# A change to a kernel

A Trainium2 kernel in raw Bass. Each change is traced through the code before it is run; then its result is given, and at the end why.

## The inputs

From the reference program:

~~~python
D_MODEL = 1024
BATCH = 1
SEQ = 512
DEPTH = 2
PLE_DIM = 256
EPS = 1e-6
BLOCK = 128
SB_HEADS = 8
SB_DIM = 64
SB_WIDTH = SB_HEADS * SB_DIM
HG_HEADS = 4
HG_DK = 128
HG_DV = 128
HG_QK = HG_HEADS * HG_DK
HG_V = HG_HEADS * HG_DV
HG_CHUNK = 64
AB_SPLITS = [SB_WIDTH] * 3 + [HG_QK] * 2 + [HG_V] * 2
AB_IN = sum(AB_SPLITS)
AB_OUT = SB_WIDTH + HG_V
SW_HEADS = 16
SW_KV_HEADS = 4
SW_DIM = 64
SW_GROUP = SW_HEADS // SW_KV_HEADS
WINDOW = 128
C_IN = (SW_HEADS + 2 * SW_KV_HEADS) * SW_DIM
C_OUT = SW_HEADS * SW_DIM
N_BUCKETS = 32
MAX_DISTANCE = 128
D_FF = 2816
CONV_W = 3
N_EVEN = (DEPTH + 1) // 2
N_ODD = DEPTH // 2
DEPTH_2 = 1
CHUNK = 64
Q_BLOCK = 128
DIFF_HEADS = 8
DIFF_DH = 64
DIFF_W = DIFF_HEADS * 2 * DIFF_DH
CH_HEADS = 8
CH_DH = 64
CH_W = CH_HEADS * CH_DH
CH_LEFT = 8
REL_CLIP = 128
PEER_HEADS = 8
PEER_NKEYS = 128
PEER_NEXP = PEER_NKEYS * PEER_NKEYS
PEER_DKEY = 128
PEER_TOPK = 16
PEER_BLOCK = 128
IN_COLS = sum(IN_SIZES)
_drawn_inputs = setup_inputs
def setup_inputs(seed=0):
    out = dict(first_inputs(seed))
    for name, value in second_inputs(seed + 1).items():
        if name != "x":
            out[name + "_2"] = value
    return out
def setup_inputs(seed=0):
    import zlib
    import numpy as np
    out = dict(_drawn_inputs(seed))
    spreads = {}
    factors = {'mix_norm': 3.307,
     'hg_out_norm': 5.742,
     'q_norm': 8.0,
     'k_norm': 8.0,
     'sinks': 8.0,
     'ffn_norm': 3.113,
     'ffn_conv_b': 3.078,
     'ple_norm': 8.0,
     'norm1_w_2': 6.333,
     'b_gate_2': 8.0,
     'diff_lq1_2': 8.0,
     'diff_lk1_2': 5.402,
     'diff_lq2_2': 4.599,
     'diff_lk2_2': 3.41,
     'diff_subln_w_2': 8.0,
     'chunk_rel_bias_2': 8.0,
     'norm2_w_2': 8.0,
     'peer_wq_2': 6.434,
     'peer_keys_2': 6.447,
     'peer_u_2': 7.09,
     'peer_v_2': 6.433,
     'final_norm_w_2': 2.782}
    for name, (base, spread) in spreads.items():
        noise = np.random.default_rng([zlib.crc32(name.encode()), seed]).standard_normal(out[name].shape)
        drawn = base * np.exp(spread * noise) if base else spread * noise
        out[name] = __import__('jax').numpy.asarray(drawn.astype(out[name].dtype))
    for name, factor in factors.items():
        out[name] = (out[name] * factor).astype(out[name].dtype)
    return out
~~~

## The kernel

This version passes the check below. Parts that the changes do not touch are left out, as marked.

~~~python
import math
from contextlib import ExitStack, contextmanager
import numpy as np
import concourse.bass as bass
import concourse.mybir as mybir
F32 = mybir.dt.float32
F32R = mybir.dt.float32r
U32 = mybir.dt.uint32
I32 = mybir.dt.int32
ACT = mybir.ActivationFunctionType
ALU = mybir.AluOpType
AX = mybir.AxisListType
P = 128
TOKENS = 512
BLOCKS = TOKENS // P
DENSE_BLOCKS = BLOCKS - 1
DENSE = DENSE_BLOCKS * P
# ... lines 18 to 30 left out
BUCKETS, WINDOW, MAX_DISTANCE = 32, 128, 128
# ... lines 32 to 38 left out
NEG = -1e30
CONST_WIDTHS = dict(ident=P, ones=P, neg_tri=P, neg_ones=P, neg_mask=P, strict=P, head_pair=P, iota=P,
                    distance=TOKENS, slopes=DIFF_HEADS, eps=1)
# ... lines 42 to 46 left out
def offsets(widths):
    at, out = 0, {}
    for name, width in widths.items():
# ... lines 50 to 54 left out
def t5_bucket(distance):
    exact = BUCKETS // 2
    large = exact + (np.log(np.maximum(distance, exact) / exact) / math.log(MAX_DISTANCE / exact)
                     * (BUCKETS - exact)).astype(np.int32)
    return np.where(distance < exact, np.maximum(distance, 0), np.minimum(large, BUCKETS - 1))
def constants():
    row, col = np.arange(P)[:, None], np.arange(P)[None, :]
    c = {}
    c["ident"] = row == col
# ... lines 64 to 70 stand in the diff
    y = np.arange(TOKENS)[None, :]
    c["distance"] = np.where((row < 64) & (y >= 448), 1e32, np.abs(row + 384 - y))
    levels = [((row // (2 * m)) == (col // (2 * m))) & (row % (2 * m) < m) & (col % (2 * m) >= m)
              for m in (64, 32, 16, 8, 4, 2, 1)]
    masks = np.concatenate(levels + [row == col], axis=1)
    c["slopes"] = np.broadcast_to(np.exp2(-8.0 * np.arange(1, 9) / DIFF_HEADS), (P, DIFF_HEADS))
    c["eps"] = np.full((P, 1), EPS)
    u = np.arange(2 * WINDOW + P - 1)[None, :]
    distance = 2 * WINDOW - 1 - u
    band = (distance >= 0) & (distance < WINDOW)
    buckets = np.where(row < BUCKETS, (t5_bucket(distance) == row) & band,
                       np.where((row == BUCKETS) & ~band, NEG, 0.0))
    resident = np.concatenate([np.broadcast_to(c[n], (P, w)).astype(np.float32)
                               for n, w in CONST_WIDTHS.items()], axis=1)
    return resident, masks.astype(np.float32), buckets.astype(np.float32)
# ... lines 86 to 88 left out
class Split:
    def __init__(self, memory, tiles, low=None):
        self.memory, self.tiles = memory, tiles
        self.low_memory = cut(memory, tiles * TOKENS, tiles * TOKENS) if low is None else low
# ... lines 93 to 96 left out
    def high(self, n):
        return cut(self.memory, n * TOKENS, TOKENS)
    def low(self, n):
        return cut(self.low_memory, n * TOKENS, TOKENS)
    def __call__(self, n):
        return self.high(n), self.low(n)
def cut(ap, start, size):
    return ap[:, bass.ds(start, size)]
# ... lines 105 to 114 left out
KB = 1024
X_AT = 14 * KB
B_AT = X_AT + 32 * KB
HN_AT = B_AT + 56 * KB
SMALL_AT = HN_AT + 32 * KB
def split_product(k, out, left, right, start, stop):
    for n, (a, b) in enumerate(((0, 0), (1, 0), (0, 1))):
        last = k.nc.tensor.matmul(out, left[a], right[b], start=start and n == 0, stop=stop and n == 2,
                                  skip_group_check=True)
# ... lines 124 to 126 left out
class Core:
    def __init__(self, nc, ctx, dram):
        self.nc, self.ctx, self.dram = nc, ctx, dram
        self.period = None
        self.h = self.sbuf("residual", [P, D_TILES * TOKENS])
# ... lines 132 to 138 left out
        self.banks = ctx.enter_context(nc.psum_tensor("banks", [P, 8, 512], F32))
        self.raw_in = [self.sem(f"weights_raw_in_{i}") for i in range(RING)]
        self.high_made = self.sem("weights_high_made")
        self.weights_ready = [self.sem(f"weights_split_{i}") for i in range(RING)]
        self.weights_used = [self.sem(f"weights_used_{i}") for i in range(RING)]
        self.meetings = self.sem("meetings")
        self.held = self.sem("held")
        self.filled = self.sem("dense_filled")
        self.freed = {"vector": self.sem("dense_freed_vector"), "scalar": self.sem("dense_freed_scalar")}
        self.x_high, self.x_low, self.squared, self.summed, self.inverted = (
            self.sem(s) for s in ("operand_high", "operand_low", "squared", "squares_summed", "norm_inverted"))
# ... lines 150 to 156 left out
    def scope(self, at=None):
        before = self.pointer
        if at is not None:
            self.pointer = at
        yield
        self.pointer = before
    def take(self, columns, dtype=F32):
        self.named += 1
        at = self.arena + self.pointer
        self.pointer += (4 * columns + 31) // 32 * 32
        return self.nc.alloc_sbuf_tensor_at(f"memory_{self.named}", [P, columns], dtype, offset=at)[:, :]
    def take_split(self, tiles):
        return Split(self.take(2 * tiles * TOKENS, F32R), tiles)
    def reserve(self, name, count):
        before = self.counts.get(name, 0)
        self.counts[name] = before + count
        return before
    def sem(self, name):
        if self.period is None:
            return self.ctx.enter_context(self.nc.semaphore(name))
        self.period_sems.append(self.period.enter_context(self.nc.semaphore(name)))
        return self.period_sems[-1]
# ... lines 179 to 182 left out
    def sem_from_one(self, name):
        self.from_one.append(self.sem(name))
        return self.from_one[-1]
    def plan(self, periods):
        stages, before = [], []
# ... lines 188 to 200 left out
    def opening(cleared, from_one):
        def tensor(pe):
            for sem in cleared:
                pe.sem_clear(sem)
            for sem in from_one:
                pe.sem_inc(sem, 1)
        return tensor
    def const(self, name):
        at, width = CONST_AT[name]
        return self.consts[:, at:at + width]
    def column(self, name, index=None):
        at, width = COLUMN_AT[name]
# ... lines 213 to 216 left out
        at = place * 2 * SLOT + n * P
# ... lines 218 to 241 left out
        self.memory = k.banks[:, index, :]
        self.before = k.users.get(index)
# ... lines 244 to 258 left out
        self.memory, self.before, self.free = k.banks[:, index, :], k.users.get(index), free
# ... lines 260 to 264 left out
    def __init__(self, k, memory, tiles, low=None):
# ... lines 266 to 279 left out
        begun, last = split_product(k, bank.memory, weight(k, pe, first + kk), operand(kk), kk == 0, kk == ktiles - 1)
# ... lines 281 to 283 left out
class Norm:
    def __init__(self, k, gain, memory, common, by_token=False):
        self.k, self.gain, self.memory, self.by_token = k, gain, memory, by_token
# ... lines 287 to 297 left out
    def scalar_tile(self, act, n):
        k = self.k
        h = cut(k.h, n * 512, 512)
        k.nc.scalar.activation(self.out.high(n), h, ACT.Copy, scale=k.column(self.gain, n)).then_inc(k.x_high, 1)
# ... lines 302 to 316 left out
    def tensor_sums(self, pe):
# ... lines 318 to 320 left out
        k.nc.tensor.matmul(self.sum_bank.memory, k.const("ones"), self.total, start=True,
                           stop=True).then_inc(k.filled, 1)
        if self.by_token:
            self.token_bank.await_free(pe)
            for b in range(BLOCKS):
                mm = k.nc.tensor.matmul(self.token_bank.memory[:, b:b + 1], self.total[:, b * P:(b + 1) * P],
                                        k.const("ones")[:, 0:1], start=True, stop=True, skip_group_check=True)
            mm.then_inc(k.filled, 1)
    def scalar_root(self, act):
        k = self.k
        self.sum_bank.await_filled(act)
        k.nc.scalar.activation(self.deviation, self.sum_bank.memory, ACT.Sqrt, bias=k.const("eps"),
                               scale=1.0 / D_MODEL).then_inc(k.freed["scalar"], 1)
        if self.by_token:
            self.token_bank.await_filled(act)
            k.nc.scalar.activation(self.token_deviation, self.token_bank.memory[:, 0:BLOCKS], ACT.Sqrt,
                                   bias=k.const("eps"), scale=1.0 / D_MODEL).then_inc(k.freed["scalar"], 1)
# ... lines 338 to 345 left out
class Common:
    def __init__(self, k):
# ... lines 348 to 350 left out
        with k.scope(at=SMALL_AT):
# ... lines 352 to 358 left out
def first_norm(k, normed, await_columns, await_input, await_consts):
    normed.begin()
    with k.scope(at=B_AT):
# ... lines 362 to 364 left out
    def scalar(act):
# ... lines 366 to 368 left out
        for n in range(D_TILES):
            await_input(act, n)
            a.activation(normed.out.high(n), tile(n), ACT.Copy, scale=k.column(normed.gain, n)).then_inc(k.x_high, 1)
# ... lines 372 to 388 left out
def normed_heads(k, normed, tiles, evacuate, parts, width, value_of, meet=False):
# ... lines 390 to 398 left out
    def tensor(pe):
# ... lines 400 to 404 left out
        for part in range(parts):
            for k0 in range(0, D_TILES, group):
# ... lines 407 to 410 left out
                for b in range(BLOCKS):
                    if k0 == 0:
                        value_banks[part][b].await_free(pe)
                    for kk in range(k0, k0 + group):
                        begun, mm = split_product(
# ... lines 416 to 419 left out
                    if k0 + group == D_TILES:
                        mm.then_inc(k.filled, 1)
# ... lines 422 to 426 left out
    def scalar(act):
        normed.scalar_root(act)
        for part in range(parts):
            for b in range(BLOCKS):
                value_banks[part][b].await_filled(act)
                k.nc.scalar.activation(value_of(part, b), value_banks[part][b].memory[:, 0:width], ACT.Copy,
# ... lines 433 to 457 left out
def feed_forward(k, layer, common, normed, after_norm):
    act_in = Operand(k, k.take(2 * FF_TILES * TOKENS, F32R), FF_TILES)
# ... lines 460 to 519 left out
    def scalar(act):
# ... lines 521 to 533 left out
        def high(s):
            act.wait_ge(multiplied, pairs_before + s + 1)
            a.activation(act_in.high(s), banks[s][1].memory, ACT.Copy).then_inc(k.x_high, 1)
# ... lines 537 to 545 left out
def layer_embedding(k, layer, common, normed, after_norm):
    source = common.embedding
    split = Operand(k, k.take(2 * PLE_TILES * TOKENS, F32R), PLE_TILES)
    scaled, gated, mixed = (k.lasting("ple_" + s) for s in ("scaled", "gated", "mixed"))
    before = layer * D_TILES
# ... lines 551 to 591 left out
    def scalar(act):
        a = k.nc.scalar
        act.wait_ge(common.embedding_in, 16 * (layer + 1))
        for n in range(PLE_TILES):
            a.activation(split.high(n), cut(source, n * 512, 512), ACT.Copy).then_inc(k.x_high, 1)
# ... lines 597 to 610 left out
class BiasRows:
    STORES = 2
    def __init__(self, k):
        self.k = k
        with k.scope(at=X_AT + 16 * KB):
            self.buckets, self.rows = k.take(BUCKET_ROWS), k.take(BUCKET_ROWS)
            self.table, self.chunk_rows = k.take(2 * REL_CLIP + 1), k.take(TOKENS + P - 1)
        self.loaded, self.built, self.written = (k.lasting("bias_" + s) for s in ("loaded", "built", "written"))
    def reserve(self):
        self.bank = Bank(self.k, "vector")
# ... lines 621 to 631 left out
    def vector(self, dve):
        k, v, chunk_rows, table = self.k, self.k.nc.vector, self.chunk_rows, self.table
        flat = TOKENS - 1 - REL_CLIP
# ... lines 635 to 637 left out
        v.tensor_scalar(chunk_rows[:, flat:], table[:, 0:TOKENS + P - 1 - flat], -1.0, None,
# ... lines 639 to 642 left out
    def store(self, act, n):
        k = self.k
        if n == 0:
            act.wait_ge(self.built, 2)
            rows, heads, width, to = self.chunk_rows, CH_HEADS, TOKENS + P - 1, k.dram["chunk_rows"]
# ... lines 648 to 657 left out
def opening_layer(k, common, hn, after_norm):
    LEVELS, PERIOD, STICK_AT, LAST = 7, 8, 9, 40
    BANDS = (0, 1, 3, 2)
    BAND_AT, BAND_SIZE = {0: 0, 1: 512, 3: 896, 2: 1024}, {j: TOKENS - P * j for j in range(BLOCKS)}
# ... lines 662 to 667 left out
        return [k.take(512, dtype) for _ in range(count)]
    with k.scope(at=X_AT):
        values_b, values_a = units(BLOCKS), units(BLOCKS)
        part, softplus, behind_0, behind_1, odd_queries = (k.take(n) for n in (1280, 1280, 256, 128, 512))
    with k.scope(at=B_AT):
        queries_a, keys_a, queries_b, keep, decay, forget = (units(4) for _ in range(6))
        k_turned, to_end, from_start, states = units(4)
    gathered, gated, squares, silu_gate = k_turned, to_end, from_start, decay
    difference, scores = forget[0:2], forget[2:4]
# ... lines 677 to 682 stand in the diff
    zero, one, inverse, share, lower, rest, chunk_decay, sums, factor = (columns(4) for _ in range(9))
    class Mixed(Operand):
        def high(self, n):
            return (stick_high if n % 2 else head_high)[n // 2]
        def low(self, n):
            return (stick_low if n % 2 else head_low)[n // 2]
    mixed = Mixed(k, stick_high[0], D_TILES, stick_low[0])
    (lower_made, sigmoids, adjusted, logged_f, scanned, silu_q, cleared,
     subtracted, exped, parts, crossed, merged, turned_k, k_copied, decayed, updated, states_made, attended, squared,
     sized, rooted, inverted_o, gathered_up, turned_out, gated_up, silu_g) = (k.sem("head_" + s) for s in (
# ... lines 693 to 695 left out
    (scored, absolute, exp_neg, log1p, summed, exponents, weighted, applied, half_high, half_low) = (
        k.sem("stick_" + s) for s in ("scored", "absolute", "exp_neg", "log1p", "softplus", "exponents", "weights",
                                      "applied", "half_high", "half_low"))
    behind_made, halves_cleared = k.sem("stick_behind"), k.sem("stick_halves_cleared")
    masks_in = k.sem("level_masks_in")
# ... lines 701 to 721 left out
    def stick_at(t):
        h, v = divmod(t - STICK_AT, 4)
# ... lines 724 to 752 left out
    def band_bank(j):
        at = BAND_AT[j]
        return cut(stick_banks[at // 512].memory, at % 512, BAND_SIZE[j])
# ... lines 756 to 764 left out
    def tensor(pe):
        mm = k.nc.tensor.matmul
# ... lines 767 to 813 left out
        def cross(kind, i, level):
            bank = await_cross_bank(use_of[kind, i, level])
            if kind == "level":
# ... lines 817 to 823 left out
                for c in range(BLOCKS):
                    t = slice(c * P, (c + 1) * P)
                    last = mm(bank[:, t], left[:, t], right[:, t], start=True, stop=True)
                last.then_inc(crossed, 1)
            elif kind == "turn":
                pe.wait_ge(decayed, 2 * i + 1)
                for c in range(BLOCKS - 1):
                    t = slice(c * P, (c + 1) * P)
                    last = k.nc.tensor.transpose(bank[:, t], to_end[:, t], k.const("ident"))
                last.then_inc(turned_k, 1)
            else:
# ... lines 835 to 837 left out
                for c in range(BLOCKS - 1):
                    t = slice(c * P, (c + 1) * P)
                    last = mm(bank[:, t], k_turned[:, t], cut(values_b[c], i * P, P), start=True, stop=True)
                last.then_inc(updated, 1)
        def attend(i):
# ... lines 843 to 849 left out
            for c in range(BLOCKS):
                t = slice(c * P, (c + 1) * P)
                last = mm(out_bank.memory[:, t], scores[i % 2][:, t], cut(values_b[c], i * P, P), start=True,
                          stop=c == 0, skip_group_check=True)
                if c:
                    last = mm(out_bank.memory[:, t], from_start[:, t], cut(states, (c - 1) * P, P), start=False,
                              stop=True, skip_group_check=True)
            last.then_inc(attended, 1)
        def turn_out(i):
            pe.wait_ge(gathered_up, i + 1)
            for c in range(BLOCKS):
                t = slice(c * P, (c + 1) * P)
                last = k.nc.tensor.transpose(out_bank.memory[:, t], gathered[:, t], k.const("ident"))
            last.then_inc(turned_out, 1)
        def stick_scores(h):
            pair = h // 2
# ... lines 866 to 871 stand in the diff
                dense[3 * pair - 1].await_read(pe)
            if h == 0:
                for bank in stick_banks:
                    bank.await_free(pe)
            elif h % 2:
                pe.wait_ge(half_low, pair + 1)
            else:
                pe.wait_ge(k.x_low, mixed.made_before + 2 * pair)
            pe.wait_ge(weighted, 3 * h)
# ... lines 881 to 887 stand in the diff
        def stick_triangles(h):
            pe.wait_ge(summed, 3 * h + 3)
            for j in BANDS:
                mm(band_bank(j), k.const("neg_tri"), band(softplus, j), start=False, stop=j == 3,
                   skip_group_check=True)
        def stick_ones(h):
            pe.wait_ge(behind_made, 3 * h + 3)
            for j in (0, 1, 2):
                last = mm(cut(band_bank(j), P, P), k.const("neg_ones"), cut(band(softplus, j + 1), 0, P), start=False,
                          stop=j == 2, skip_group_check=True)
                if j < 2:
                    last = mm(cut(band_bank(j), 2 * P, (2 - j) * P), k.const("neg_ones"), behind_1 if j else behind_0,
                              start=False, stop=True, skip_group_check=True)
                last.then_inc(exponents, 1)
        def stick_apply(h):
# ... lines 903 to 905 left out
            for j in range(BLOCKS):
                last = mm(stick_banks[0].memory[rows_of(h), j * P:TOKENS], cut(values_a[j], h * 64, 64), band(weights, j),
                          start=j == 0, stop=j == BLOCKS - 1, skip_group_check=True)
# ... lines 909 to 945 left out
    def vector(dve):
# ... lines 947 to 968 left out
        def scan(n):
            dve.wait_ge(logged_f, n + 1)
            for c in range(BLOCKS):
                t = slice(c * P, (c + 1) * P)
                v_.tensor_tensor_scan(decay[n][:, t], k.const("ones"), forget[n][:, t], 0.0, ALU.mult,
                                      ALU.add).then_inc(scanned, 1)
        def subtract(i, level):
# ... lines 976 to 987 left out
            meet = before[:, :, m - 1:m].broadcast_to([P, TOKENS // (2 * m), m])
# ... lines 989 to 1147 left out
    def scalar(act):
# ... lines 1149 to 1165 left out
        def copy_k(i):
# ... lines 1167 to 1169 left out
            a.activation(cut(k_turned, 0, 384), cut(cross_banks[use_of["turn", i, 0] % 2].memory, 0, 384),
                         ACT.Copy).then_inc(k_copied, 1)
# ... lines 1172 to 1174 left out
        def root(i):
            act.wait_ge(sized, i + 1)
            a.activation(factor, sums, ACT.Sqrt, bias=k.const("eps"), scale=1.0 / P).then_inc(rooted, 1)
# ... lines 1178 to 1180 left out
        def head_high_part(i):
            act.wait_ge(gated_up, i + 1)
            a.activation(mixed.high(2 * i), gated, ACT.Copy).then_inc(k.x_high, 1)
# ... lines 1184 to 1200 left out
        def stick_high_part(h):
            rows, n = rows_of(h), h // 2
            act.wait_ge(applied, h + 1)
            a.activation(stick_high[n][rows, :], stick_banks[0].memory[rows, :],
                         ACT.Copy).then_inc(k.x_high if h % 2 else half_high, 1)
        def evacuate_values(part, out):
            for b in range(BLOCKS):
                value_banks[part][b].await_filled(act)
                a.activation(out[b], value_banks[part][b].memory, ACT.Copy,
# ... lines 1210 to 1222 left out
            made[4 + n].await_read(act)
            a.activation(queries_b[n], queries_b[n], ACT.Silu).then_inc(silu_q, 1)
        for t in range(LAST + 1):
            active, (h, v) = heads_at(t), stick_at(t)
            for i, u in active:
                if 1 <= u <= LEVELS:
                    exponent(i, u - 1)
                if u == 8:
# ... lines 1231 to 1236 stand in the diff
                stick_softplus(h)
            if v == 1:
                stick_logs(h)
            if v == 2:
                stick_weights(h)
            if v == 3:
                stick_high_part(h)
            for i, u in active:
# ... lines 1245 to 1265 left out
        self.memory, self.at = k.take(count), 0
# ... lines 1267 to 1269 left out
def window_layer(k, common, normed, after_norm):
    STEPS, LAST, PAIRS, BAND = 32, 35, SW_HEADS // 2, 2 * P + 1
    with k.scope(at=X_AT):
# ... lines 1273 to 1276 left out
    with k.scope(at=0):
        probs = [k.take(2 * BAND) for _ in range(3)]
    with k.scope(at=B_AT):
# ... lines 1280 to 1282 left out
    with k.scope(at=B_AT):
# ... lines 1284 to 1286 left out
    with k.scope(at=SMALL_AT + 64):
# ... lines 1288 to 1335 left out
    def tensor(pe):
        mm = k.nc.tensor.matmul
        def square_sums(bank, of):
            return mm(bank, k.const("head_pair"), of, start=True, stop=True)
# ... lines 1340 to 1359 left out
        def score(t):
# ... lines 1361 to 1366 left out
            for f in range(2):
                if t == 0:
                    score_banks[f].await_free(pe)
                    mm(cut(score_banks[f].memory, 2 * P, 1), k.const("ident"), cut(k.const("strict"), 0, 1), start=True,
# ... lines 1371 to 1374 left out
                mm(cut(score_banks[f].memory, 2 * P - width(t), width(t)), normed_q[i % 2][rows, n * P:(n + 1) * P],
# ... lines 1376 to 1383 left out
        def turn_probs(t):
            bank = await_turn_bank(turn_uses["probs", t])
            pe.wait_ge(evened, 2 * t + 2)
            for f in range(2):
                for at in range(0, width(t), P):
                    last = k.nc.tensor.transpose(cut(bank, f * 256 + at, P), cut(buffer(t, f), at, P), k.const("ident"))
# ... lines 1390 to 1394 left out
        def apply(t):
# ... lines 1396 to 1405 left out
            for at in range(0, width(t), P):
                block = n + 1 - (width(t) - at) // P
                for f in range(2):
                    last = mm(bank[64 * f:64 * f + 64, n * P:(n + 1) * P],
                              cut(values, block * 256 + i // 2 * 64, 64), cut(turned[t % 3], f * 256 + at, P),
                              start=at == 0, stop=at + P == width(t), skip_group_check=True)
# ... lines 1412 to 1563 left out
    def scalar(act):
# ... lines 1565 to 1571 left out
        def opening_root(n):
            sums[n].await_filled(act)
            a.activation(first_deviation[n], sums[n].memory, ACT.Sqrt, bias=k.const("eps"),
                         scale=1.0 / 64 if n < 2 else 1.0).then_inc(k.freed["scalar"], 1)
        def opening_value(b):
            value_banks[b].await_filled(act)
            a.activation(cut(values, b * 256, 256), value_banks[b].memory[:, 0:256], ACT.Copy,
                         scale=normed.token_rstd[:, b:b + 1]).then_inc(k.freed["scalar"], 1)
        def copy_keys(j):
            for half in range(2):
# ... lines 1582 to 1584 left out
                a.activation(cut(key_pairs[to, :], at, 512), cut(key_pairs[of, :], at, 512), ACT.Copy).then_inc(keys_copied, 1)
# ... lines 1586 to 1589 left out
        def copy(t):
# ... lines 1591 to 1594 left out
            a.activation(halves(turned[t % 3], t), halves(turn_banks[use % 2].memory, t), ACT.Copy).then_inc(copied, 1)
# ... lines 1596 to 1598 left out
        def root(i):
# ... lines 1600 to 1602 left out
            a.activation(deviation, turn_banks[use % 2].memory, ACT.Sqrt, bias=k.const("eps")).then_inc(rooted, 1)
        def high(i):
            act.wait_ge(attended, 4 * i + 4)
            a.activation(mixed.high(i), out_banks[i % 2].memory, ACT.Copy).then_inc(k.x_high, 1)
# ... lines 1607 to 1643 left out
def branches(k, common, normed, after_norm):
    DIFF_STEPS, STEPS, LAST = 32, 48, 53
    with k.scope(at=X_AT):
# ... lines 1647 to 1654 left out
    with k.scope(at=X_AT):
# ... lines 1656 to 1660 left out
    with k.scope(at=gate_at):
        merged_high = k.take(8 * 512, F32R)
    with k.scope(at=low_at):
        merged = Operand(k, merged_high, 8, k.take(8 * 512, F32R))
    with k.scope(at=SMALL_AT + 64):
# ... lines 1666 to 1714 left out
    last = [(Bank(k, "vector"), Bank(k, None, (gated_c, n + 1)), Bank(k, None, (k.x_low, merged.made_before + n + 1)))
            for n in range(D_TILES)]
# ... lines 1717 to 1728 left out
        at = t // 4 % 2 * 8 + (f * 4 + t % 4 if t < DIFF_STEPS else t % 4 * 2 + f)
# ... lines 1730 to 1734 left out
    def tensor(pe):
        mm = k.nc.tensor.matmul
        def score(t):
            for f in range(2):
# ... lines 1739 to 1748 left out
                mm(score_banks[f].memory[:, 0:(n + 1) * P], queries[rows, tile * 512 + n * P:tile * 512 + (n + 1) * P],
# ... lines 1750 to 1756 left out
        def turn_probs(t, f):
# ... lines 1758 to 1762 left out
            for b in range(t % 4 + 1):
                last_turn = k.nc.tensor.transpose(bank[:, b * P:(b + 1) * P], buffer(t, f)[:, b * P:(b + 1) * P],
                                                  k.const("ident"))
            last_turn.then_inc(turned_up, 1)
        def apply(t, f):
# ... lines 1768 to 1778 left out
            for b in range(n + 1):
# ... lines 1780 to 1783 left out
                applied = mm(out, turned[number % 3][:, b * P:(b + 1) * P], value, start=b == 0, stop=b == n,
                             skip_group_check=True)
            applied.then_inc(attended, 1)
        def turn_out(group):
            bank = await_turn_bank(turn_uses[group])
            pe.wait_ge(gathered_up, group + 1)
            for b in range(BLOCKS):
                last_turn = k.nc.tensor.transpose(bank[:, b * P:(b + 1) * P],
                                                  gathered[group % 2][:, b * P:(b + 1) * P], k.const("ident"))
# ... lines 1793 to 1841 left out
    def vector(dve):
# ... lines 1843 to 1861 left out
        def mask(pair):
            dve.wait_ge(table_in[pair % 2], 16 * (pair // 2 + 1))
            both = cut(table, pair % 2 * 1024, 1024).rearrange("p (h n) -> p h n", h=2)
            v.memset(both[0:64, :, 448:512], -NEG).then_inc(masked, 1)
# ... lines 1866 to 1973 left out
    def scalar(act):
        a = k.nc.scalar
        def make_bias(head):
            if head >= 2:
                act.wait_ge(biased, 8 * (head - 1))
            a.activation(bias[head % 2], k.const("distance"), ACT.Copy,
                         scale=cut(k.const("slopes"), head, 1)).then_inc(bias_made, 1)
        def load_table(pair):
# ... lines 1982 to 1985 left out
            act.dma_start(cut(table, pair % 2 * 1024, 1024).rearrange("p (h n) -> p h n", h=2),
                          skewed(k.dram["chunk_rows"][2 * pair:2 * pair + 2], 2, TOKENS + P - 1, TOKENS)
# ... lines 1988 to 1992 left out
        def copy(t, f):
# ... lines 1994 to 1998 left out
            a.activation(turned[number % 3][:, 0:w], turn_banks[use % 2].memory[:, 0:w], ACT.Copy).then_inc(copied, 1)
# ... lines 2000 to 2006 left out
        def high(group):
            operand, n = (out_d, group) if group < 8 else (out_c, group - 8)
            act.wait_ge(turned_up, turn_uses[group] + 1)
            a.activation(operand.high(n), turn_banks[turn_uses[group] % 2].memory, ACT.Copy,
                         scale=k.column("subln", 0) if group < 8 else 1.0).then_inc(k.x_high, 1)
        def merged_high_tile(n):
            act.wait_ge(merge_made, n + 1)
            a.activation(merged.high(n), last[n][2].memory, ACT.Copy).then_inc(k.x_high, 1)
# ... lines 2015 to 2056 left out
def expert_layer(k, common, normed):
    SLOTS, UNITS = PEER_KEYS // 2, 2 * PEER_KEYS
    BATCH, DEPTH, PORTION, GROUP, GROUPS_KEPT = 4, 4, 32, 4, 3
    batches, per_portion, portions = DENSE // BATCH, PORTION // BATCH, DENSE // PORTION
# ... lines 2061 to 2078 left out
    with k.scope(at=HN_AT):
        hn = Operand(k, k.take(2 * D_TILES * TOKENS, F32R), D_TILES)
    key_table = common.embedding
    with k.scope(at=X_AT):
        scores = [k.take(lists * P), k.take(lists * P)]
        sums = [k.take(PEER_HEADS * TOPK * TOPK) for _ in range(2)]
    with k.scope(at=B_AT):
        queries = k.take(D_TILES * TOKENS)
        turned = k.take(3 * DENSE)
        buffers = [k.take(2 * DENSE) for _ in range(2)]
# ... lines 2089 to 2094 left out
    with k.scope(at=X_AT):
        staging = [k.take(PEER_KEYS * PORTION) for _ in range(2)]
    with k.scope(at=scratch_at):
# ... lines 2098 to 2102 left out
    with k.scope(at=X_AT):
        gates, kept = [k.take(GROUP * DENSE) for _ in range(2)], [k.take(GROUP * DENSE) for _ in range(2)]
        assert k.pointer <= B_AT
    with k.scope(at=scratch_at):
        gates.insert(1, k.take(GROUP * DENSE))
        kept.insert(1, k.take(GROUP * DENSE))
        assert k.pointer <= scratch_at + 16 * KB
    with k.scope(at=B_AT):
        operand = k.take(2 * 4 * DENSE, F32R)
    with k.scope(at=B_AT):
        of_block = [k.take(D_MODEL) for _ in range(BLOCKS)]
    with k.scope(at=HN_AT):
        parts = [k.take(D_MODEL) for _ in range(2 * BLOCKS)]
    with k.scope(at=HN_AT):
        gain_row, results = k.take(D_MODEL), [k.take(D_MODEL) for _ in range(2)]
    with k.scope(at=HN_AT + 16 * KB):
# ... lines 2119 to 2130 left out
    gated = [cut(x, 0, DENSE) for x in common.work[2:4]]
# ... lines 2132 to 2135 left out
    def hn_tile(side, n):
        half = cut(hn.memory, side * D_TILES * TOKENS, D_TILES * TOKENS)
# ... lines 2138 to 2140 left out
    def operand_high(n):
        return cut(operand, n * DENSE, DENSE)
    def operand_low(n):
        return cut(operand, (4 + n) * DENSE, DENSE)
# ... lines 2145 to 2152 left out
    uses, before = [], []
    for i, home in enumerate(homes):
        uses.append(homes[:i + 1].count(home))
        before.append(max([j for j in range(i) if homes[j] == home], default=None))
# ... lines 2157 to 2181 left out
    shares = cut(scratch_bank.memory, 0, DENSE)
# ... lines 2183 to 2185 left out
    tokens = k.banks[:, 6:8, :].rearrange("p b n -> p (b n)")
# ... lines 2187 to 2195 left out
        place, half = unit_place(unit)[0], unit % 2 * D_MODEL
# ... lines 2197 to 2245 left out
        at = slot - first_slot - SLOTS
# ... lines 2247 to 2257 left out
    def tensor(pe):
        mm = k.nc.tensor.matmul
        def score(r, s):
# ... lines 2261 to 2269 left out
            b = ORDER[r]
            half = slice(64 * s, 64 * s + 64)
            for h in range(PEER_HEADS):
                last = mm(score_banks[h // 4].memory[:, h % 4 * P:(h % 4 + 1) * P],
                          queries[half, (b * PEER_HEADS + h) * P:(b * PEER_HEADS + h + 1) * P],
                          key_table[half, h * P:(h + 1) * P], start=True, stop=True, skip_group_check=True)
            last.then_inc(scored, 1)
        def turn_residual():
# ... lines 2278 to 2285 stand in the diff
            for n in range(D_TILES):
                for side in range(2):
                    last = mm(tokens[:, n * P:(n + 1) * P], hn_tile(side, n)[:, DENSE_BLOCKS].bitcast(F32),
                              k.const("ident"), start=side == 0, stop=side == 1, skip_group_check=True)
            last.then_inc(tokens_turned, 1)
        def hidden(n):
            bank = hidden_banks[n]
            bank.await_free(pe)
            unit_begins(pe, n)
            for kk in range(D_TILES):
                if n == 0:
                    hn.await_tile(pe, kk)
                begun, last = split_product(k, by_block(cut(bank.memory, 0, DENSE)),
# ... lines 2299 to 2303 left out
        def turn_choices(r):
# ... lines 2305 to 2308 left out
            for n in range(3):
                last = k.nc.tensor.transpose(score_banks[0].memory[:, n * P:(n + 1) * P], chosen[:, n * P:(n + 1) * P],
                                             k.const("ident"))
            last.then_inc(turned_up, 1)
        def matrix(g):
# ... lines 2314 to 2322 left out
            for t in range(BATCH):
                last = mm(by_key[:, t, :], cut(hots[g % DEPTH], t * P, P), cut(hots[g % DEPTH], (BATCH + t) * P, P),
                          start=True, stop=True, skip_group_check=True)
# ... lines 2326 to 2339 left out
                    score(r, n - SCORE_AT[r])
                if n == TURN_AT[r]:
                    turn_choices(r)
            hidden(n)
            for g in matrix_after.get(n, ()):
                matrix(g)
        for b in range(DENSE_BLOCKS):
            for half in range(2):
# ... lines 2348 to 2356 stand in the diff
                             (2 * place + side) * SLOT + (e % 2 + 1) * D_MODEL] for side in range(2)]
            return split_product(
                k, out_banks[2 * b + half].memory, [x[:, b * P:(b + 1) * P] for x in (operand_high(e % 4), operand_low(e % 4))],
                [w[:, half * 512:(half + 1) * 512] for w in values], False, e == PEER_KEYS - 1)
        for e in range(PEER_KEYS - 2):
            unit_begins(pe, PEER_KEYS + e)
            pe.wait_ge(ready, e + 1)
            for b in range(DENSE_BLOCKS):
# ... lines 2365 to 2379 left out
    def sparse(dve, i):
        v = k.nc.vector
        j = i % DOTS
        row = gathered[homes[i]]
# ... lines 2384 to 2386 left out
        if i < DOTS:
            v.tensor_tensor_reduce(out=row, in0=row, in1=tokens, scale=1.0, scalar=0.0, op0=ALU.mult, op1=ALU.add,
                                   accum_out=cut(hid, j, 1)).then_inc(eaten, 1)
        else:
# ... lines 2391 to 2395 left out
            v.scalar_tensor_tensor(out=tokens, in0=row, scalar=cut(applied, j, 1), in1=tokens if j else residual,
                                   op0=ALU.mult, op1=ALU.add).then_inc(eaten, 1)
    def vector(dve):
# ... lines 2399 to 2413 left out
        def route(r):
# ... lines 2415 to 2425 left out
            def ranked(count, width, values, spare, top, where):
# ... lines 2427 to 2431 left out
                for n in range(count):
                    v.max_index(of(where, n, TOPK)[:, 0:8].bitcast(U32), of(top, n, TOPK)[:, 0:8], of(values, n, width))
# ... lines 2434 to 2438 left out
                for n in range(count):
                    last = v.max_index(of(where, n, TOPK)[:, 8:16].bitcast(U32), of(top, n, TOPK)[:, 8:16],
# ... lines 2441 to 2446 left out
            v.tensor_copy(ranks_row, k.const("iota")[:, 0:TOPK])
# ... lines 2448 to 2483 left out
        def one_hot(g):
# ... lines 2485 to 2487 left out
            v.tensor_tensor(hots[g % DEPTH].rearrange("p (s t n) -> p s t n", s=2, t=BATCH),
                            iota.unsqueeze(1).unsqueeze(1).broadcast_to(both),
                            turned[:, 0:2 * DENSE].rearrange("p (s t) -> p s t", s=2)[
# ... lines 2491 to 2497 left out
        def gate(e):
# ... lines 2499 to 2504 left out
            if group == 0:
                n = PEER_KEYS - GROUP + e
                dve.wait_ge(activated, n + 1)
                hidden_part = cut(buffers[n // 2 % 2], n % 2 * DENSE, DENSE)
            else:
                hidden_part = cut(kept[place], e % GROUP * DENSE, DENSE)
# ... lines 2511 to 2570 left out
    def scalar(act):
        a = k.nc.scalar
        def unit_split(unit):
# ... lines 2574 to 2580 left out
            a.activation(high, raw, ACT.Copy).then_inc(unit_high, 1)
        def copy_scores(r, s):
# ... lines 2583 to 2585 left out
            for n in range(2):
                a.activation(scores[0][:, (2 * s + n) * 512:(2 * s + n + 1) * 512], score_banks[n].memory,
                             ACT.Copy).then_inc(copied, 1)
        def keep_residual():
            act.wait_ge(residual_turned, 1)
            act.wait_ge(k.x_low, hn.made_before + D_TILES)
            for n in range(2):
                a.activation(residual[:, n * 512:(n + 1) * 512], token_banks[n].memory, ACT.Copy).then_inc(residual_kept, 1)
        def activate(n):
# ... lines 2595 to 2598 left out
            a.activation(buffer[:, n % 2 * DENSE:(n % 2 + 1) * DENSE], cut(bank.memory, 0, DENSE),
# ... lines 2600 to 2603 left out
        def empty_choices(r):
            b = ORDER[r]
            act.wait_ge(turned_up, r)
            for n in range(3):
                a.activation(cut(turned, n * DENSE + b * P, P), score_banks[0].memory[:, n * P:(n + 1) * P],
                             ACT.Copy).then_inc(emptied, 1)
        def copy_matrix(g):
# ... lines 2611 to 2616 left out
            a.activation(by_key[:, :, at:at + BATCH],
                         score_banks[g % 2].memory.rearrange("p (n t) -> p n t", t=BATCH),
                         ACT.Copy).then_inc(matrix_copied, 1)
# ... lines 2620 to 2623 left out
        def scale_rows(g):
            act.wait_ge(hot, g + 1)
            for t in range(BATCH):
                row = cut(hots[g % DEPTH], t * P, P)
                a.activation(row, row, ACT.Copy, scale=cut(turned, 2 * DENSE + g * BATCH + t, 1)).then_inc(scaled, 1)
        act.dma_start(key_table, k.dram["peer_keys"]).then_inc(keys_in, 16)
        normed.scalar_root(act)
        for n in range(D_TILES):
            act.wait_ge(normalised, n + 1)
            a.activation(hn_tile(0, n), by_block(common.work[n % 2]), ACT.Copy).then_inc(k.x_high, 1)
# ... lines 2634 to 2641 left out
        for n in range(PEER_KEYS):
            for r in range(1, BLOCKS):
                if n in (SCORE_AT[r], SCORE_AT[r] + 1):
                    copy_scores(r, n - SCORE_AT[r])
                if n == TURN_AT[r]:
                    empty_choices(r)
                    if r == BLOCKS - 1:
                        a.activation(iota, k.const("iota"), ACT.Copy).then_inc(iota_placed, 1)
                        act.wait_ge(emptied, 3 * DENSE_BLOCKS)
                        a.activation(shares, cut(turned, 2 * DENSE, DENSE), ACT.Copy).then_inc(iota_placed, 1)
# ... lines 2652 to 2665 left out
        for e in range(PEER_KEYS):
# ... lines 2667 to 2677 left out
            a.activation(operand_high(e % 4), gated[e % 2], ACT.Copy).then_inc(high_made, 1)
            if e >= 3:
                unit_split(PEER_KEYS + e)
        a.activation(spare[:, 0:1], k.const("eps"), ACT.Sqrt)
        for n, b in enumerate(ORDER):
# ... lines 2683 to 2690 left out
            a.activation(deviation[:, BLOCKS + n:BLOCKS + n + 1], deviation[:, n:n + 1], ACT.Sqrt, bias=k.const("eps"),
# ... lines 2692 to 2767 left out
def program(nc, dram):
    ctx = ExitStack()
    with ctx:
        k = Core(nc, ctx, dram)
        with k.scope(at=0):
            common = Common(k)
        with k.scope(at=X_AT):
            x = k.take(2 * D_TILES * TOKENS, F32R)
        with k.scope(at=HN_AT):
            hn = k.take(2 * D_TILES * TOKENS, F32R)
# ... lines 2778 to 2782 left out
        def layer(i):
            with k.scope(at=B_AT):
                stages = [load_embedding(k, i, common)] + feed_forward(k, i, common, ffn_norm[i], ple_norm[i])
            with k.scope(at=B_AT):
# ... lines 2787 to 2859 left out
def weight_stream(a):
# ... lines 2861 to 2869 left out
    def alternating(gate, mix):
        both = [feature(w, t).reshape(D_TILES, t, P, P) for w, t in ((gate, D_TILES), (mix, PLE_TILES))]
        return np.concatenate(both, axis=1).reshape(-1, P, P)
# ... lines 2873 to 2891 left out
    qd, kd, vd, qc, kc, vc, gd, gc = np.split(w2, np.cumsum([1024] * 3 + [512] * 3 + [1024] * 2)[:-1], axis=1)
    def woven(*parts):
        return np.concatenate([feature(w, t).reshape(-1, t, P, P) for w, t in parts], axis=1).reshape(-1, P, P)
# ... lines 2895 to 2901 left out
    v = np.roll(v, 4, axis=0)
    tiles += [u.reshape(-1, P, P), v.reshape(-1, P, P)]
    stream = np.concatenate(tiles)
    return np.ascontiguousarray(stream.reshape(-1, SLOT_TILES, P, P).transpose(0, 2, 1, 3)).reshape(-1, P, SLOT)
def column_array(a):
    def down(v):
        return v.reshape(-1, P).T
    def rows(v):
        return np.broadcast_to(v.reshape(1, -1), (P, v.size))
# ... lines 2911 to 2916 left out
    c["q_norm"], c["k_norm"] = (np.concatenate([a[n][0]] * 2)[:, None] for n in ("q_norm", "k_norm"))
    c["b_gate"], c["sinks"] = down(a["b_gate_2"][0]), rows(a["sinks"][0])
    c["lambdas"] = rows(np.concatenate([a[n][0] for n in ("diff_lq1_2", "diff_lk1_2", "diff_lq2_2", "diff_lk2_2")]))
    c["rel_bias"] = np.repeat(np.concatenate([a["rel_bias"], np.ones((P - BUCKETS, SW_HEADS), np.float32)]),
                              P // SW_HEADS, axis=1)
    out = np.concatenate([c[n] for n in COLUMN_WIDTHS], axis=1)
    assert out.shape == (P, COLUMN_N)
    return np.ascontiguousarray(out)
def feature_major(x, tiles):
    return np.ascontiguousarray(x.reshape(TOKENS, tiles, P).transpose(2, 1, 0)).reshape(P, tiles * TOKENS)
def host_arrays(a):
    keys = a["peer_keys_2"][0].transpose(1, 3, 0, 2).reshape(P, PEER_HEADS * PEER_KEYS)
    table = np.ascontiguousarray(a["chunk_rel_bias_2"][0][:, ::-1])
    resident, masks, buckets = constants()
    return {"x": feature_major(a["x"][0], D_TILES), "consts": resident, "masks": masks, "buckets": buckets, "columns": column_array(a),
            "weights": weight_stream(a), "final_row": np.ascontiguousarray(np.broadcast_to(a["final_norm_w_2"], (P, D_MODEL))),
            "peer_keys": np.ascontiguousarray(keys),
            "peer_u": np.ascontiguousarray(a["peer_u_2"][0]), "peer_v": np.ascontiguousarray(a["peer_v_2"][0]),
            "p": np.stack([feature_major(a["p"][i, 0], PLE_TILES).reshape(P, PLE_TILES, TOKENS) for i in range(2)]),
            "chunk_table": table}
def build(nc, shapes):
    dram = {n: nc.dram_tensor(f"in_{n}", s, F32, kind="ExternalInput").ap() for n, s in shapes.items()}
# ... lines 2939 to 2953 left out
~~~

## The check

Each version is built for the chip and then run in the instruction-level simulator with its race detector on. The run must end, and the outputs must be finite and agree with the reference within bounds. A version can fail by a data race, a semaphore race, a deadlock, NaN or inf, wrong values, a read of memory that it has not written, or a refusal by the build. The simulator fills memory that was never written with NaN and refuses most reads of bytes that still belong to an earlier tile. The race detector takes semaphore waits and drains, with what follows from them, as order. Queue order serves between TensorE's matmuls and transposes, except in the row-tile case below; on another engine it does not order a compute instruction's write after an earlier compute instruction's read, whatever the distance. It also counts as data races, when nothing orders them, two engines on one PSUM bank and 32-partition quadrant, reads included; two matmuls from different row tiles of one tiling mode into one bank and quadrant; and two Pool instructions in which different Q7 cores both read or both write the same 16 partitions, the cores being counted from each operand's start partition. A wait on an engine's compute instruction covers its earlier compute instructions. Most reads of SBUF or PSUM bytes last written under another tensor's name are refused, padding included.

## Change 1, to the kernel above

~~~diff
--- before.py
+++ after.py
@@ -64,7 +64,7 @@
     c["ones"] = np.ones((P, P))
     c["neg_tri"] = np.where(row >= col, -1.0, 0.0)
     c["neg_ones"] = -np.ones((P, P))
-    c["neg_mask"] = np.where(row >= col, NEG, 0.0)
+    c["neg_mask"] = np.where(row >= col, -2.0 ** 100, 0.0)
     c["strict"] = row < col
     c["head_pair"] = (row // 64) == (col // 64)
     c["iota"] = np.broadcast_to(col, (P, P))
@@ -677,6 +677,9 @@
     q_part, k_part = common.work[0:2], common.work[2:4]
     with k.scope(at=B_AT):
         stick_high, head_low, head_high, stick_low = (units(4, F32R) for _ in range(4))
+    with k.scope(at=B_AT + 48 * KB):
+        exact = {name: k.take(P, F32R) for name in ('ident', 'neg_mask')}
+    exact_made = k.sem("exact_constants")
     masks, weights = common.embedding, part
     with k.scope(at=SMALL_AT + 64):
         columns = Columns(k, 40)
@@ -866,6 +869,7 @@
             queries = odd_queries if h % 2 else queries_a[pair]
             if h == 0:
                 pe.wait_ge(halves_cleared, 1 + SB_HEADS // 2)
+                pe.wait_ge(exact_made, len(exact))
             if pair == 0:
                 made[9].await_read(pe)
             else:
@@ -881,7 +885,7 @@
             for j in BANDS:
                 mm(band_bank(j), keys_a[pair][:, j * P:(j + 1) * P], queries[:, j * P:TOKENS],
                    start=j != 3, stop=False, skip_group_check=True)
-                last = mm(cut(band_bank(j), 0, P), k.const("ident"), k.const("neg_mask"), start=False, stop=True,
+                last = mm(cut(band_bank(j), 0, P), exact["ident"], exact["neg_mask"], start=False, stop=True,
                           skip_group_check=True)
                 if j != 1:
                     last.then_inc(scored, 1)
@@ -1231,6 +1235,9 @@
                     end_exponents(i)
                 if u == 9:
                     copy_k(i)
+            if t == STICK_AT - 2:
+                for name, tile in exact.items():
+                    a.activation(tile, k.const(name), ACT.Copy).then_inc(exact_made, 1)
             if t == STICK_AT:
                 rows.await_written(act)
             if v == 0:
@@ -2278,8 +2285,8 @@
             for bank in token_banks:
                 bank.await_free(pe)
             for n in range(D_TILES):
-                last = mm(tokens[:, n * P:(n + 1) * P], cut(k.h, n * TOKENS + DENSE, P), k.const("ident"), start=True,
-                          stop=True, skip_group_check=True)
+                last = k.nc.tensor.transpose(tokens[:, n * P:(n + 1) * P], cut(k.h, n * TOKENS + DENSE, P),
+                                             k.const("ident"))
             last.then_inc(residual_turned, 1)
         def turn_tokens():
             pe.wait_ge(residual_kept, 2)
@@ -2348,9 +2355,8 @@
                 bank = out_banks[2 * b + half]
                 bank.await_free(pe)
                 for n in range(4):
-                    mm(bank.memory[:, n * P:(n + 1) * P],
-                       cut(k.h, (4 * half + n) * TOKENS + b * P, P), k.const("ident"), start=n == 0, stop=False,
-                       skip_group_check=True)
+                    k.nc.tensor.transpose(bank.memory[:, n * P:(n + 1) * P],
+                                          cut(k.h, (4 * half + n) * TOKENS + b * P, P), k.const("ident"))
         def apply(e, b, half):
             place = unit_place(PEER_KEYS + e)[0]
             values = [k.ring[:, (2 * place + side) * SLOT + e % 2 * D_MODEL:
~~~

### Trace

1. The diff in order.
- `constants()`: `neg_mask` changes from -1e30 to -2^100 on and below the diagonal.
- `opening_layer`: two F32R tiles [128, 128], `exact["ident"]` and `exact["neg_mask"]`, are taken at `B_AT + 48 * KB`. A semaphore `exact_made` is added.
- `stick_scores`: at h == 0 PE waits for `exact_made` >= 2. The mask matmul now takes both F32R tiles, into `stick_banks`.
- Scalar loop: at t == STICK_AT - 2, two ACT copies fill the tiles.
- `turn_residual`: eight identity matmuls become transposes into `tokens` (banks 6 and 7).
- Expert-layer preload of `out_banks`: four identity matmuls with `start=n == 0` become four transposes per bank.

2. Values of the mask. -2^100 is about -1.27e30, finite, and a power of two. An identity product with one nonzero term gives -2^100 or zero. Both F32R operands hold 0, 1 or a power of two, so rounding loses nothing. Added to a score of ordinary size it still swamps it, as -1e30 did. No printed line compares this constant with `NEG`. The numerical part holds.

3. Operands of the new matmul. Left and right are both F32R [128, 128] in SBUF, and the output is 128 fp32 columns of a PSUM bank. Its flags are unchanged: `start=False, stop=True`. ACT writes the F32R tiles through F32R-typed outputs from `k.const(name)`, as the other high parts are made. The operands are legal.

4. First fill. STICK_AT is 9, so the copies stand at t = 7 in ACT's program. Each increments `exact_made`, giving 2. PE waits for `len(exact)` = 2 before the scores of h = 0. Later heads are behind that wait in PE's program. The semaphore counts meet, and the initial writes are ordered before h = 0. Whether the bytes keep their contents is the next question.

5. Addresses. `units(n)` takes n tiles of 512 columns, 2048 bytes per partition each. In the block at `B_AT`, six groups of four come first:
- `queries_a`: 0 to 8 KiB
- `keys_a`: 8 to 16 KiB
- `queries_b`: 16 to 24 KiB
- `keep`: 24 to 32 KiB
- `decay`: 32 to 40 KiB
- `forget`: 40 to 48 KiB

The next line, in the same scope, is `k_turned, to_end, from_start, states = units(4)`. So `k_turned` is 48 to 50 KiB, `to_end` 50 to 52, `from_start` 52 to 54 and `states` 54 to 56, which ends at `HN_AT`. `exact["ident"]` takes bytes 49152 to 49663 from `B_AT`, and `exact["neg_mask"]` 49664 to 50175. Both lie inside `k_turned`, columns 0 to 255. Nothing is out of space, but the bytes have two owners.

6. Is `k_turned` idle while the stick heads run? ACT's loop says `if u == 9: copy_k(i)`, and `copy_k` writes `cut(k_turned, 0, 384)`, bytes 0 to 1535 of that tile. This covers both exact tiles completely. For the first head, under PERIOD = 8 and the first head beginning at t = 0, this is t = 9; the body of `heads_at` is left out, but the fill at t = 7 and use of the tiles through the loop make the overlap in life plain. The next heads copy again about t = 17, 25 and 33. Also `gathered = k_turned`, so the gathered head output is stored in the same tile, and PE reads it in `turn_out`.

7. Readers by hand. `stick_at` uses `divmod(t - STICK_AT, 4)`: ACT handles h = 0 at t = 9, h = 1 at t = 13, h = 2 at t = 17, and h = 7 at t = 37. `stick_scores(h)` reads the exact tiles for every h, four mask matmuls each. The fill happens once, at t = 7, and no line renews it. Could h = 1 read before `copy_k(0)`? `stick_scores(1)` has `pe.wait_ge(weighted, 3)`, while those weights come from ACT's `stick_weights(0)` at t = 11, after `copy_k(0)` in ACT's program. The chain puts the overwrite before the h = 1 read. The bytes were then last written under the name of `k_turned` or its alias, and the simulator refuses that read. If it let it pass, whatever was last stored in `k_turned` would stand in for ident and mask.

8. The h = 0 read against `copy_k(0)`. The copy waits for `turned_k`, which PE raises in `cross("turn", ...)`. If the scores stand before that turn in PE's program, the wait covers them. If they stand after it, no printed wait holds back the copy, and a data race or an already foreign read follows. The PE loop that fixes this order is left out, so this race is possible only.

9. `turn_residual`. Each transpose puts a [128, 128] fp32 block into its own columns of banks 6 and 7. Nothing accumulates there before ACT copies it out at `residual_turned`. The last instruction still increments that semaphore, and the free waits remain. With `k.h` and ident both fp32, this hunk closes on the copy in `keep_residual`.

10. Preload of `out_banks`. Before, only n = 0 had `start`, so the bank's bits were cleared once and all 512 columns were set afterwards. `apply` then calls `split_product` with start False to add onto the residual. The transposes have no `start` argument printed. The Trainium skill's PSUM page says `first_mm` clears the bits over the whole 2 KiB bank. If each transpose starts a group, n = 3 leaves bits set only on columns 384 to 511, and the first `apply` overwrites columns 0 to 383, losing the residual there. The flag of the transpose is not printed. This would be wrong values, but far later than the opening layer.

11. Weighing. The exact tiles share bytes with `k_turned`, which ACT rewrites between the fill and the h = 1 scores on every schedule. The possible race at h = 0 depends on unseen order, and the lost preload comes in the last layer. The forecast is a refused read of bytes that belong to another tile, in the opening layer's stick scores.

Verdict before the run: it reads memory that it has not written, or goes out of bounds (chance of passing: 3 in 100).

### Result

The version failed with a data race.

~~~text
RaceCondition: Single-core race (core 0)
WRITE(memory_63_111) without proper synchronization with prior op READ(memory_83_131) which is PE instruction #485, but this WRITE is only synchronized with PE instructions through #476.
Prior Instruction I-2999 :  PE Matmult out=[dt.float32@banks_set+2560:[[4096, 128], [1, 128]]] in=[dt.float32r@memory_84_132_set:[[128, 128], [1, 128]], dt.float32r@memory_83_131_set:[[128, 128], [1, 128]]] start_tensor_calc=False stop_tensor_calc=True tile_size=(128, 128) tile_position=(0, 0)  update:S[stick_scored]++1
Current Instruction I-24646 : ACT Activation wait:S[head_turned_k]>=1 out=[dt.float32@memory_63_111_set:[[512, 128], [1, 384]]] in=[dt.float32@banks_set+1024:[[4096, 128], [1, 384]], 0, 1, 0] func=ActivationFunctionType.Copy  update:S[head_k_copied]++1
~~~

## Trying a fix

Steps 5 and 8 found it: memory_83_131 lies inside memory_63_111 (k_turned), and ACT's write waits only for head_turned_k, reaching PE #476, not mask read #485. The tiles need bytes idle throughout. Step 10's preload is mended too: starting transposes clear earlier bits; non-starting ones meet stale ones.

~~~diff
--- before.py
+++ after.py
@@ -678,5 +678,5 @@
     with k.scope(at=B_AT):
         stick_high, head_low, head_high, stick_low = (units(4, F32R) for _ in range(4))
-    with k.scope(at=B_AT + 48 * KB):
+    with k.scope(at=B_AT - KB):
         exact = {name: k.take(P, F32R) for name in ('ident', 'neg_mask')}
     exact_made = k.sem("exact_constants")
@@ -2356,6 +2356,7 @@
                 bank.await_free(pe)
                 for n in range(4):
-                    k.nc.tensor.transpose(bank.memory[:, n * P:(n + 1) * P],
-                                          cut(k.h, (4 * half + n) * TOKENS + b * P, P), k.const("ident"))
+                    mm(bank.memory[:, n * P:(n + 1) * P],
+                       cut(k.h, (4 * half + n) * TOKENS + b * P, P), k.const("ident"), start=n == 0, stop=False,
+                       skip_group_check=True)
         def apply(e, b, half):
             place = unit_place(PEER_KEYS + e)[0]
~~~

The X_AT scope ends at 16384 + 5120 + 5120 + 1024 + 512 + 2048 = 30208 bytes. The two tiles now take 31744 to 32767, directly below B_AT, where no printed opening tile lies. The bias rows start at 16 KiB and likely end below 23 KiB. Later writes of x likely follow the stick heads through the output projection. The restored preload sets bits across each bank. A left-out user of that last KiB is the main risk. Chance of passing: 84 in 100.

The patched version passed the check.

The run confirms that the moved tiles and the restored preload pass together; the patched version was not run on a chip. The move cures the race by giving the tiles bytes that `copy_k` does not write, with no added wait. They are not bytes of their own: `x`, taken at `X_AT` in `program` with 32 KiB, covers them too. That its accesses are ordered around the mask reads rests on left-out lines and on the run. The transposes into `out_banks` are given up, while those in `turn_residual` stay. No run tested the preload hunk alone, so its fault is not proven: neither the transpose's flag nor any stale bits are shown. The forecast rests partly on left-out lines, as its "likely" says.

## Why change 1 failed

The rule is in the check's text: semaphore waits and drains, with what follows from them, count as order, so ACT's write needs a wait that reaches PE's earlier read. The wait on `turned_k` reaches PE only through #476, and the read is #485. Before the change the mask matmul read `k.const`, which `copy_k` does not write. On a chip too, the Trainium skill's architecture page calls unsynchronised access to the same memory a real hazard.

The trace in hindsight. Steps 5 and 6 found the shared bytes correctly. Step 8 named the very pair, the head 0 scores against `copy_k(0)`, but called the race "possible only". Step 11 then ranked the refused read at h = 1 above it.

The PE order of turn and scores is left out; the message shows the turn first. Still, step 7's own chain placed `copy_k(0)` before the h = 1 read, so a race at that copy would be met first. Printed ACT code gave a hint: at one `t` it issues `copy_k` before `stick_softplus`, and no printed wait ties the copy to `scored`. The h = 1 refusal was not run.

Step 10's lost residual preload was not run either, and the flag of the transpose is not printed. The patched version does not have that risk, since its preload is again the one from before the change.

To carry over. When new tiles are placed at a hand-written offset, add up the byte ranges of every tile alive there. If one overlaps, check that the first overwriting instruction is ordered after every earlier read of those bytes before ranking a later stale read as the first failure.
